# A change to a kernel

A Trainium2 kernel in Tile for eight cores. Each change is traced through the code before it is run; then its result is given, and at the end why.

## The inputs

From the reference program:

~~~python
D_MODEL = 1024
BATCH = 1
SEQ = 256
DEPTH = 1
PLE_DIM = 256
SGU_CHUNK = 128
SGU_GROUPS = 8
SGU_WIDTH = D_MODEL
SGU_GROUP_DIM = SGU_WIDTH // SGU_GROUPS
ATT_HEADS = 16
HEAD_DIM = 64
ATT_WIDTH = ATT_HEADS * HEAD_DIM
MOBA_BLOCK = 256
MOBA_TOPK = 3
Q_CHUNK = 64
REL_BUCKETS = 32
REL_MAX_DIST = 1024
D_FF = 4 * D_MODEL
EPS = 1e-6
SPLITS = (SGU_WIDTH, SGU_WIDTH, ATT_WIDTH, ATT_WIDTH, ATT_WIDTH, D_MODEL, D_MODEL)
IN_COLS = sum(SPLITS)
kernel_name = "hybrid_gmlp_moba_gated_block"
_gather_blocks = jax.vmap(jax.vmap(lambda blocks, idx: blocks[idx]))
_drawn_inputs = setup_float32
def setup_float32(seed: int = 0) -> dict:
    key = jax.random.key(0)
    ks = jax.random.split(key, 20)
    f32 = jnp.float32
    nrm = lambda k, shape, s: jax.random.normal(k, shape, f32) * s
    L = DEPTH
    return {
        "x": nrm(ks[0], (BATCH, SEQ, D_MODEL), 1.0),
        "p": nrm(ks[1], (DEPTH, BATCH, SEQ, PLE_DIM), 1.0),
        "norm_mix_g": 1.0 + nrm(ks[2], (L, D_MODEL), 0.05),
        "w_in": nrm(ks[3], (L, D_MODEL, IN_COLS), D_MODEL ** -0.5),
        "w_sgu_spatial": nrm(ks[4], (L, SGU_GROUPS, SGU_CHUNK, SGU_CHUNK), SGU_CHUNK ** -0.5),
        "b_sgu_spatial": 1.0 + nrm(ks[5], (L, SGU_GROUPS, SGU_CHUNK), 0.1),
        "ln_v_g": 1.0 + nrm(ks[6], (L, SGU_WIDTH), 0.05),
        "ln_v_b": nrm(ks[7], (L, SGU_WIDTH), 0.02),
        "rel_bias": nrm(ks[8], (REL_BUCKETS, ATT_HEADS), 0.5),
        "w_out": nrm(ks[9], (L, D_MODEL, D_MODEL), D_MODEL ** -0.5),
        "norm_ffn_g": 1.0 + nrm(ks[10], (L, D_MODEL), 0.05),
        "w_ff1": nrm(ks[11], (L, D_MODEL, D_FF), D_MODEL ** -0.5),
        "w_ff2": nrm(ks[12], (L, D_FF, D_MODEL), D_FF ** -0.5),
        "norm_ple_g": 1.0 + nrm(ks[13], (L, D_MODEL), 0.05),
        "w_ple_gate": nrm(ks[14], (L, D_MODEL, D_MODEL), D_MODEL ** -0.5),
        "w_ple_proj": nrm(ks[15], (L, PLE_DIM, D_MODEL), PLE_DIM ** -0.5),
        "norm_final_g": 1.0 + nrm(ks[16], (D_MODEL,), 0.05),
    }
def setup_float32(seed=0):
    import zlib
    import numpy as np
    out = dict(_drawn_inputs(seed))
    spreads = {}
    factors = {'ln_v_g': 4.606, 'ln_v_b': 8.0, 'norm_ple_g': 25.019}
    for name, (base, spread) in spreads.items():
        noise = np.random.default_rng([zlib.crc32(name.encode()), seed]).standard_normal(out[name].shape)
        drawn = base * np.exp(spread * noise) if base else spread * noise
        out[name] = __import__('jax').numpy.asarray(drawn.astype(out[name].dtype))
    for name, factor in factors.items():
        out[name] = (out[name] * factor).astype(out[name].dtype)
    return out
def setup_inputs():
    return {k: jnp.asarray(v).astype(jnp.bfloat16) for k, v in setup_float32(0).items()}
~~~

## The kernel

This version passes the check below.

~~~python
import numpy as np
import ml_dtypes
import concourse.bass as bass
from concourse import mybir
BF = mybir.dt.bfloat16
F32 = mybir.dt.float32
ALU = mybir.AluOpType
ACTF = mybir.ActivationFunctionType
AX = mybir.AxisListType
EngineType = mybir.EngineType
G = [list(range(8))]
EPS = 1e-6
NEG = -1e30
CORES = ("core_a", "core_b", "hbm")
def input_shard_spec():
    return {
        "w_sgu_spatial": (None, CORES, None, None),
        "b_sgu_spatial": (None, CORES, None),
        "ln_v_g": (None, CORES),
        "ln_v_b": (None, CORES),
        "rel_bias": (None, CORES),
        "w_out": (None, None, CORES),
        "norm_ffn_g": (None, CORES),
        "w_ff1": (None, None, CORES),
        "w_ff2": (None, CORES, None),
        "w_ple_proj": (None, None, CORES),
    }
def bucket_of(n):
    if n < 16:
        return n
    nf = np.float32(n)
    v = np.log(nf / np.float32(16)) / np.float32(np.log(64.0)) * np.float32(16)
    return min(16 + int(v), 31)
def consts():
    oh = np.zeros((33, 384), np.float32)
    for m in range(384):
        d = 255 - m
        oh[bucket_of(d) if d >= 0 else 32, m] = 1
    return oh
def kernel(tc, ins, outs):
    nc = tc.nc
    out = outs[0]
    oh_d = nc.inline_tensor(consts().astype(ml_dtypes.bfloat16), name="onehot_c")
    with (
        tc.sbuf_pool(name="sb", bufs=1) as sb,
        tc.psum_pool(name="pp", bufs=7) as pp,
        tc.manual_schedule(engines={EngineType.PE, EngineType.Activation, EngineType.DVE, EngineType.SP}),
    ):
        def ps(shape=(128, 512), dt=F32):
            return pp.tile(list(shape), dt, tag="ps", name="ps")
        def bcast(stream, out_ap, in_ap, **kw):
            with tc.collective(replica_groups=G, shared_outs=[out_ap], sems=1, stream=stream) as cc:
                (recv,) = cc.sems
                inc = cc.remote_dma_broadcast_einops(out_ap, in_ap, remote_sem=recv, **kw)
                cc.wait_inc(recv, inc, acquire=[out_ap])
        def after(dma, *insts):
            for i in insts:
                tc.add_manual_dep(dma.ins, i.ins.name,
                                  mybir.DependencyInfo(mybir.DependencyClass.Sync, mybir.DependencyReason.DATA),
                                  reason="queue order")
        xs = sb.tile([128, 2, 1024], BF, name="xs")
        ident = sb.tile([128, 128], BF, name="ident")
        vec = sb.tile([32, 128], BF, name="vec")
        tab = sb.tile([33, 2], BF, name="tab")
        oh = sb.tile([33, 384], BF, name="oh")
        jrev = sb.tile([128, 128], BF, name="jrev")
        sel = sb.tile([128, 2, 32], BF, name="sel")
        onesq = sb.tile([128, 128], BF, name="onesq")
        ws = sb.tile([128, 128], BF, name="ws")
        vec2 = sb.tile([32, 128], BF, name="vec2")
        bs = sb.tile([1, 128], BF, name="bs")
        lnb = sb.tile([1, 128], BF, name="lnb")
        grp = sb.tile([128, 128], F32, name="grp")
        pf = sb.tile([128, 2, 256], BF, name="pf")
        gf = sb.tile([128, 256], BF, name="gf")
        dum = sb.tile([128, 512], BF, name="dum")
        ones = sb.tile([1, 128], BF, name="ones")
        nc.vector.memset(vec[:], 0.0)
        nc.vector.memset(tab[32:33, :], NEG)
        nc.vector.memset(onesq[:], 1.0)
        nc.gpsimd.affine_select(ident[:], onesq[:], [[-1, 128]], ALU.is_equal, 0.0, base=0, channel_multiplier=1)
        nc.gpsimd.affine_select(jrev[:], onesq[:], [[1, 128]], ALU.is_equal, 0.0, base=-127, channel_multiplier=1)
        nc.vector.memset(dum[:], 0.0)
        nc.vector.memset(vec2[:], 0.0)
        nc.vector.memset(ones[:], 1.0)
        qT = sb.tile([128, 2, 256], BF, name="qT")
        nc.vector.memset(qT[:], 0.0)
        nc.vector.memset(sel[:], 0.0)
        dps = pp.tile([128, 512], F32, tag="dm", name="dm", bufs=1)
        def warm(n):
            for _ in range(n):
                nc.tensor.matmul(dps[:], dum[:, 0:128], dum[:], start=True, stop=True)
        nh = sb.tile([128, 2], F32, name="nh")
        nc.vector.memset(nh[:], -0.5)
        epst = sb.tile([128, 1], F32, name="epst")
        nc.vector.memset(epst[:], EPS)
        onesf = sb.tile([128, 128], F32, name="onesf")
        nc.gpsimd.memset(onesf[:], 1.0)
        def rsq(name, o, ms, n):
            t = sb.tile([128, n], F32, name=name + "_m")
            nc.vector.tensor_scalar(t[:], ms, EPS, None, ALU.add)
            nc.gpsimd.tensor_tensor(o, t[:], nh[:, 0:n], ALU.pow)
        pid_pe = nc.tensor.partition_id()
        warm(3)
        x0 = ins["x"][0]
        nc.sync.dma_start(out=xs[:, 0, :], in_=x0[0:128, :])
        nc.scalar.dma_start(out=xs[:, 1, :], in_=x0[128:256, :])
        nc.scalar.dma_start(out=vec[0:8, :], in_=ins["norm_mix_g"][0].rearrange("(k p) -> k p", p=128))
        pid = nc.sync.partition_id()
        gl = sb.tile([1, 1], F32, name="gl")
        nc.scalar.activation(gl[:], ones[0:1, 0:1], ACTF.Gelu_apprx_tanh)
        ssq = sb.tile([128, 4], F32, name="ssq")
        junk = sb.tile([128, 1024], BF, name="junk")
        junk2 = sb.tile([128, 1024], BF, name="junk2")
        dg = sb.tile([128, 2, 128], BF, name="dg")
        rx = sb.tile([128, 2], F32, name="rx")
        rxm = sb.tile([128, 2], F32, name="rxm")
        def sumsq(b):
            nc.scalar.activation(junk[:, 0:512], xs[:, b, 0:512], ACTF.Square, scale=1.0 / 32,
                                 accum_out=ssq[:, 2 * b:2 * b + 1])
            nc.vector.scalar_tensor_tensor(junk2[:, 0:512], xs[:, b, 512:1024], 1.0 / 1024, xs[:, b, 512:1024],
                                           ALU.mult, ALU.mult, accum_out=ssq[:, 2 * b + 1:2 * b + 2])
        wsrc = ins["w_in"][0].rearrange("(k p) (s r c) -> s p k r c", p=128, s=7, r=8)
        w = {}
        names = ["u", "v", "q", "k", "va", "ga", "gb"]
        wd = {}
        for nm in ["v", "k", "q", "va", "u", "ga", "gb"]:
            s = names.index(nm)
            w[nm] = sb.tile([128, 8, 128], BF, name="w_" + nm)
            src = wsrc[s, :, :, bass.ds(pid, 1), :].rearrange("p k r c -> p k (r c)")
            wd[nm] = nc.sync.dma_start(out=w[nm][:], in_=src)
            if nm == "v":
                nc.sync.dma_start(out=tab[0:32, :], in_=ins["rel_bias"][:, :])
                nc.sync.dma_start(out=oh[:], in_=oh_d[:, :])
            if nm == "q":
                hk = sb.tile([128, 2, 256], BF, name="hk")
                u_sb = sb.tile([2, 384], BF, name="u_sb")
                tps = [ps((128, 1024), BF) for _ in range(4)]
                vt_ps = ps((128, 1024), BF)
                u_ps = ps()
                def tr(b):
                    for k in range(8):
                        c0 = (k % 2) * 256 + b * 128
                        nc.tensor.transpose(tps[k // 2][:, c0:c0 + 128], xs[:, b, k * 128:(k + 1) * 128], ident[:])
                vT = sb.tile([128, 32], F32, name="vT")
                hT = sb.tile([128, 8, 256], BF, name="hT")
                def ev_dve(q):
                    nc.vector.tensor_tensor(hT[:, 2 * q:2 * q + 2, :],
                                            tps[q][:, 0:512].rearrange("p (k t) -> p k t", k=2),
                                            vT[:, 2 * q:2 * q + 2].unsqueeze(2).to_broadcast((128, 2, 256)), ALU.mult)
                def ev_act(q):
                    for k in (2 * q, 2 * q + 1):
                        c0 = (k % 2) * 256
                        nc.scalar.activation(hT[:, k, :], tps[q][:, c0:c0 + 256], ACTF.Copy, scale=vT[:, k:k + 1])
                tr(0)
                nc.tensor.transpose(vt_ps[:, 0:32], vec[:], ident[0:32, 0:32])
                tr(1)
                nc.tensor.matmul(u_ps[0:2, 0:384], tab[:], oh[:], start=True, stop=True)
                sumsq(0)
                sumsq(1)
                sq2 = ssq[:].rearrange("p (b z) -> p z b", z=2)
                nc.vector.scalar_tensor_tensor(rxm[:], sq2[:, 0, :], EPS, sq2[:, 1, :], ALU.add, ALU.add)
                irx = nc.gpsimd.tensor_tensor(rx[:], rxm[:], nh[:], ALU.pow)
                for dst, src in ((vec2[0:8, :], ins["norm_ple_g"][0].rearrange("(k p) -> k p", p=128)),
                                 (vec2[8:9, :], ins["norm_ffn_g"][:, :]), (vec2[9:10, :], ins["ln_v_g"][:, :]),
                                 (bs[:], ins["b_sgu_spatial"][0]), (lnb[:], ins["ln_v_b"][:, :])):
                    after(nc.gpsimd.dma_start(out=dst, in_=src), irx)
                nc.vector.tensor_copy(vT[:], vt_ps[:, 0:32])
                ev_act(1)
                ev_dve(0)
                nc.vector.tensor_copy(u_sb[:], u_ps[0:2, 0:384])
                ev_dve(2)
                ev_act(3)
                for b in range(2):
                    nc.vector.tensor_scalar(dg[:, b, :], ident[:], rx[:, b:b + 1], None, ALU.mult)
            if nm == "va":
                nc.sync.dma_start(out=ws[:], in_=ins["w_sgu_spatial"][0, 0])
                for h in range(2):
                    us = u_sb[h:h + 1, :]
                    hank = bass.AP(tensor=us.tensor, offset=us.offset, ap=[list(us.ap[0]), [1, 128], [1, 256]])
                    nc.sync.dma_start(out=hk[:, h, :], in_=hank)
        after(wd["va"], wd["v"])
        after(wd["u"], wd["k"])
        after(wd["ga"], wd["va"])
        after(wd["gb"], wd["va"])
        wo = sb.tile([128, 8, 128], BF, name="wo")
        wf1 = sb.tile([128, 8, 512], BF, name="wf1")
        wf2 = sb.tile([128, 4, 1024], BF, name="wf2")
        wg = sb.tile([128, 8, 1024], BF, name="wg")
        wp = sb.tile([128, 2, 128], BF, name="wp")
        dwo = nc.sync.dma_start(out=wo[:], in_=ins["w_out"][0].rearrange("(p k) n -> p k n", k=8))
        after(dwo, wd["u"])
        nc.sync.dma_start(out=pf[:], in_=ins["p"][0, 0].rearrange("(b p) c -> p b c", p=128))
        f1src = ins["w_ff1"][0].rearrange("(k p) n -> p k n", p=128)
        df1 = [nc.sync.dma_start(out=wf1[:, k0:k1, c0:c0 + 256], in_=f1src[:, k0:k1, c0:c0 + 256])
               for (k0, k1, c0) in ((0, 4, 0), (4, 8, 0), (0, 4, 256))]
        dwp = nc.sync.dma_start(out=wp[:], in_=ins["w_ple_proj"][0].rearrange("(p k) n -> p k n", k=2))
        df1.append(nc.sync.dma_start(out=wf1[:, 4:8, 256:512], in_=f1src[:, 4:8, 256:512]))
        f2src = ins["w_ff2"][0].rearrange("(k p) n -> p k n", p=128)
        df2 = [nc.sync.dma_start(out=wf2[:, k, c0:c1], in_=f2src[:, k, c0:c1])
               for (k, c0, c1) in ((0, 0, 512), (0, 512, 1024), (1, 0, 1024), (2, 0, 1024), (3, 0, 1024))]
        kord = (0, 2, 4, 6, 1, 3, 5, 7)
        dwg = [nc.sync.dma_start(out=wg[:, h:h + 1, :],
                                 in_=ins["w_ple_gate"][0, h * 128:(h + 1) * 128, :].rearrange("(k p) n -> p k n", p=128))
               for h in kord[0:6]]
        dgf = nc.sync.dma_start(
            out=gf[:],
            in_=ins["norm_final_g"].rearrange("(j c) -> j c", j=4).unsqueeze(1).to_broadcast((4, 32, 256)))
        dwg += [nc.sync.dma_start(out=wg[:, h:h + 1, :],
                                  in_=ins["w_ple_gate"][0, h * 128:(h + 1) * 128, :].rearrange("(k p) n -> p k n", p=128))
                for h in kord[6:8]]
        after(df1[0], wd["ga"])
        def projT(nm, h):
            t = ps()
            for k in range(8):
                nc.tensor.matmul(t[:, 0:256], w[nm][:, k, :], h[:, k, :], start=(k == 0), stop=(k == 7))
            return t
        def projN(nm, h):
            t = ps()
            for b in range(2):
                for k in range(8):
                    nc.tensor.matmul(t[:, b * 128:(b + 1) * 128], h[:, k, b * 128:(b + 1) * 128], w[nm][:, k, :],
                                     start=(k == 0), stop=(k == 7))
            return t
        v_ps = ps()
        rb_ps = ps()
        for b in range(2):
            for k in range(8):
                nc.tensor.matmul(v_ps[:, b * 128:(b + 1) * 128], hT[:, k, b * 128:(b + 1) * 128], w["v"][:, k, :],
                                 start=(k == 0), stop=(k == 7))
            if b == 0:
                nc.tensor.matmul(rb_ps[:, 0:256], onesq[:], dg[:].rearrange("p b c -> p (b c)"), start=True, stop=True)
        rb = sb.tile([128, 256], BF, name="rb")
        nc.vector.tensor_copy(rb[:], rb_ps[:, 0:256])
        h2 = sb.tile([128, 8, 256], BF, name="h2")
        def norm_h(q):
            nc.vector.tensor_tensor(h2[:, 2 * q:2 * q + 2, :], hT[:, 2 * q:2 * q + 2, :],
                                    rb[:].unsqueeze(1).to_broadcast((128, 2, 256)), ALU.mult)
        for q in range(4):
            norm_h(q)
        vg = sb.tile([128, 2, 128], F32, name="vg")
        for b in range(2):
            nc.scalar.activation(vg[:, b, :], v_ps[:, b * 128:(b + 1) * 128], ACTF.Gelu_apprx_tanh, scale=rx[:, b:b + 1])
        wsm = sb.tile([128, 128], BF, name="wsm")
        nc.gpsimd.affine_select(wsm[:], ws[:], [[-1, 128]], ALU.is_ge, 0.0, base=0, channel_multiplier=1)
        k_ps = projT("k", hT)
        kT = sb.tile([128, 256], BF, name="kT")
        st = sb.tile([128, 2, 6], F32, name="st")
        for b in range(2):
            nc.vector.bn_stats(st[:, b, :], vg[:, b, :])
        sta = sb.tile([128, 8, 12], F32, name="sta")
        bcast("e0", sta[:], st[:].rearrange("p b c -> p (b c)"), repeat="R p f -> S p R f")
        nc.vector.tensor_tensor(kT[:], k_ps[:, 0:256], rb[:], ALU.mult)
        q_ps = projT("q", h2)
        ex = sb.tile([1, 1], F32, name="ex")
        nc.scalar.activation(ex[:], vg[0:1, 0, 0:1], ACTF.Exp)
        nc.scalar.activation(qT[64:128, 1, :], q_ps[64:128, 0:256], ACTF.Copy, scale=0.125)
        nc.scalar.activation(qT[0:64, 0, :], q_ps[0:64, 0:256], ACTF.Copy, scale=0.125)
        mx = sb.tile([128, 4], F32, name="mx")
        e = sb.tile([128, 2, 384], BF, name="e")
        den = sb.tile([128, 4], F32, name="den")
        rden = sb.tile([128, 4], F32, name="rden")
        pn = [sb.tile([128, 2, (i + 1) * 128], BF, name=f"pn{i}") for i in range(2)]
        cols = [(0, 128), (128, 384)]
        va_ps = projN("va", h2)
        va = sb.tile([128, 2, 128], BF, name="va")
        nc.scalar.activation(va[:].rearrange("p b c -> p (b c)"), va_ps[:, 0:256], ACTF.Copy, scale=0.5)
        s_pss = [ps() for _ in range(2)]
        def scores(i):
            c0, c1 = cols[i]
            n = c1 - c0
            s_ps = s_pss[i]
            for h in range(2):
                nc.tensor.matmul(s_ps[:, h * n:(h + 1) * n], qT[:, h, i * 128:(i + 1) * 128], kT[:, 0:n],
                                 start=(h == 0), stop=False, skip_group_check=True)
            for h in range(2):
                nc.tensor.matmul(s_ps[:, h * n:(h + 1) * n], jrev[:], hk[:, h, 256 - n:256], start=False, stop=(h == 1),
                                 skip_group_check=True)
            nc.vector.tensor_reduce(mx[:, 2 * i:2 * i + 2], s_ps[:, 0:2 * n].rearrange("p (h n) -> p h n", h=2),
                                    AX.X, ALU.max, negate=True)
        def exps(i, h):
                c0, c1 = cols[i]
                n = c1 - c0
                s_ps = s_pss[i]
                nc.scalar.activation(e[:, h, c0:c1], s_ps[:, h * n:(h + 1) * n], ACTF.Exp,
                                     bias=mx[:, 2 * i + h:2 * i + h + 1], accum_out=den[:, 2 * i + h:2 * i + h + 1])
        scores(0)
        scores(1)
        wt_ps = ps((128, 1024), BF)
        nc.tensor.transpose(wt_ps[:, 0:128], wsm[:], ident[:])
        u_ps2 = projT("u", h2)
        exps(0, 0)
        exps(0, 1)
        exps(1, 0)
        usq = sb.tile([128, 256], F32, name="usq")
        nc.scalar.activation(usq[:], u_ps2[:, 0:256], ACTF.Square)
        exps(1, 1)
        wsT = sb.tile([128, 128], BF, name="wsT")
        nc.vector.tensor_copy(wsT[:], wt_ps[:, 0:128])
        vT2 = sb.tile([128, 32], F32, name="vT2")
        g3h = sb.tile([128, 8], F32, name="g3h")
        mv = sb.tile([128, 2, 2], F32, name="mv")
        for b in range(2):
            nc.vector.bn_aggr(mv[:, b, :], sta[:, :, b * 6:(b + 1) * 6])
        rv = sb.tile([128, 2], F32, name="rv")
        rsq("rv", rv[:], mv[:, :, 1], 2)
        def norm_p(i):
            c0, c1 = cols[i]
            nc.vector.reciprocal(rden[:, 2 * i:2 * i + 2], den[:, 2 * i:2 * i + 2])
            for h in range(2):
                nc.vector.tensor_scalar(pn[i][:, h, :], e[:, h, c0:c1], rden[:, 2 * i + h:2 * i + h + 1], None, ALU.mult)
        norm_p(0)
        uz = sb.tile([128, 256], F32, name="uz")
        nc.vector.scalar_tensor_tensor(uz[:], usq[:], 1.0 / 0.044715, u_ps2[:, 0:256], ALU.add, ALU.mult)
        vh = sb.tile([128, 2, 128], BF, name="vh")
        for b, eng in ((1, nc.gpsimd), (0, nc.vector)):
            eng.tensor_scalar(vh[:, b, :], vg[:, b, :], mv[:, b, 0:1], rv[:, b:b + 1], ALU.subtract, ALU.mult)
        norm_p(1)
        p2_ps = ps()
        nc.tensor.matmul(p2_ps[0:1, 128:256], onesq[:, 0:1], wsT[:], start=True, stop=True)
        rs = sb.tile([1, 128], BF, name="rs")
        nc.scalar.activation(rs[:], p2_ps[0:1, 128:256], ACTF.Copy)
        vt2_ps = ps((128, 1024), BF)
        nc.tensor.transpose(vt2_ps[:, 0:32], vec2[:], ident[0:32, 0:32])
        nc.scalar.activation(vT2[:], vt2_ps[:, 0:32], ACTF.Copy)
        pT = [sb.tile([128, 2, (i + 1) * 128], BF, name=f"pT{i}") for i in range(2)]
        pT_ps = []
        def trP(i):
            t = ps((128, 1024), BF)
            for h in range(2):
                for z in range(i + 1):
                    c0 = (h * (i + 1) + z) * 128
                    nc.tensor.transpose(t[:, c0:c0 + 128], pn[i][:, h, z * 128:(z + 1) * 128], ident[:])
            pT_ps.append(t)
        def evP(i):
            nc.scalar.activation(pT[i][:].rearrange("p h c -> p (h c)"), pT_ps[i][:, 0:256 * (i + 1)], ACTF.Copy)
        ga_ps = ps()
        for k in range(8):
            if k == 4:
                trP(0)
            nc.tensor.matmul(ga_ps[:, 0:256], w["ga"][:, k, :], h2[:, k, :], start=(k == 0), stop=(k == 7))
        m_ps = ps()
        nc.tensor.matmul(m_ps[:, 256:384], lnb[:], rs[:], start=True, stop=False)
        nc.tensor.matmul(m_ps[:, 256:384], ones[:], bs[:], start=False, stop=True)
        for b in range(2):
            nc.tensor.matmul(m_ps[:, b * 128:(b + 1) * 128], vh[:, b, :], wsT[:], start=True, stop=True)
        uth = sb.tile([128, 256], F32, name="uth")
        ta = sb.tile([128, 256], F32, name="ta")
        evP(0)
        nc.scalar.activation(uth[:], uz[:], ACTF.Tanh, scale=0.7978845608028654 * 0.044715)
        nc.scalar.activation(ta[:], ga_ps[:, 0:256], ACTF.Tanh, scale=0.5)
        p2 = sb.tile([128, 128], F32, name="p2")
        nc.scalar.activation(p2[:], m_ps[:, 256:384], ACTF.Copy)
        ug = sb.tile([128, 256], F32, name="ug")
        nc.vector.scalar_tensor_tensor(ug[:], uth[:], 1.0, u_ps2[:, 0:256], ALU.add, ALU.mult)
        mm = sb.tile([128, 2, 128], F32, name="mm")
        tgu = sb.tile([128, 256], F32, name="tgu")
        aa = sb.tile([128, 256], F32, name="aa")
        tb = sb.tile([128, 2, 128], F32, name="tb")
        bbm = sb.tile([128, 2, 128], F32, name="bbm")
        mg = [sb.tile([128, 128], BF, name=f"mg{b}") for b in range(2)]
        img = []
        def f_y(b, y_ps):
            for h in range(2):
                yo = y_ps[64 * h:64 * h + 64, 0:128]
                for z in range(b + 1):
                    nc.tensor.matmul(yo, va[:, z, 64 * h:64 * h + 64], pT[b][:, h, z * 128:(z + 1) * 128],
                                     start=(z == 0), stop=(z == b))
        def f_mm(b):
            nc.vector.scalar_tensor_tensor(mm[:, b, :], m_ps[:, b * 128:b * 128 + 128], vT2[:, 9:10], p2[:],
                                           ALU.mult, ALU.add)
        def f_tgu(b):
            bc = slice(b * 128, b * 128 + 128)
            nc.vector.scalar_tensor_tensor(tgu[:, bc], ta[:, bc], 1.0, ug[:, bc], ALU.add, ALU.mult)
        for b in range(2):
            bc = slice(b * 128, b * 128 + 128)
            gb_ps = ps()
            y_ps = ps()
            if b == 0:
                f_y(0, y_ps)
            for k in range(8):
                nc.tensor.matmul(gb_ps[:, 0:128], w["gb"][:, k, :], h2[:, k, bc], start=(k == 0), stop=(k == 7))
            if b == 0:
                trP(1)
            else:
                f_y(1, y_ps)
            if b == 0:
                f_tgu(0)
                f_mm(0)
                f_tgu(1)
            iaa = nc.vector.scalar_tensor_tensor(aa[:, bc], mm[:, b, :], 0.25, tgu[:, bc], ALU.mult, ALU.mult)
            nc.scalar.activation(tb[:, b, :], gb_ps[:, 0:128], ACTF.Tanh, scale=0.5)
            if b == 0:
                evP(1)
            nc.vector.scalar_tensor_tensor(bbm[:, b, :], tb[:, b, :], 1.0, y_ps[:, 0:128], ALU.add, ALU.mult)
            img.append(nc.vector.tensor_tensor(mg[b][:], bbm[:, b, :], aa[:, bc], ALU.add))
            if b == 0:
                f_mm(1)
        after(dwp, img[0])
        after(df1[3], iaa)
        mga = [sb.tile([128, 8, 128], BF, name=f"mga{b}") for b in range(2)]
        for b in range(2):
            bcast(f"e1_{b}", mga[b][:], mg[b][:], repeat="R (a b) f -> S (R a) b f", sizes={"b": 8})
        x1_ps = [ps() for _ in range(2)]
        for b in range(2):
            nc.tensor.matmul(x1_ps[b][:, 0:128], xs[:, b, bass.ds(pid_pe * 128, 128)], ident[:], start=True, stop=False)
        pt_ps = ps((128, 1024), BF)
        for kk in range(2):
            for b in range(2):
                nc.tensor.transpose(pt_ps[:, (2 * kk + b) * 128:(2 * kk + b + 1) * 128],
                                    pf[:, b, :].rearrange("p (c k) -> p k c", k=2)[:, kk, :], ident[:])
        pT2 = sb.tile([128, 2, 256], BF, name="pT2")
        nc.vector.tensor_copy(pT2[:].rearrange("p a b -> p (a b)"), pt_ps[:, 0:512])
        warm(3)
        xr = sb.tile([128, 8, 2, 2, 16], BF, name="xr")
        xg = [sb.tile([128, 128], BF, name=f"xg{b}") for b in range(2)]
        xga = [sb.tile([128, 8, 128], BF, name=f"xga{b}") for b in range(2)]
        ixg = []
        for b in range(2):
            for k in range(8):
                nc.tensor.matmul(x1_ps[b][:, 0:128], wo[:, k, :], mga[b][:, k, :], start=False, stop=(k == 7))
            ixg.append(nc.vector.tensor_scalar(xg[b][:], x1_ps[b][:, 0:128], vT2[:, 8:9], None, ALU.mult))
            nc.scalar.activation(xr[:, :, 0, b, :], x1_ps[b][:, 0:128].rearrange("p (a s) -> p s a", s=8), ACTF.Copy)
            bcast(f"e2_{b}", xga[b][:], xg[b][:], repeat="R p f -> S p R f")
        nc.vector.tensor_scalar(g3h[:], vT2[:, 0:8], 0.5, None, ALU.mult)
        g16 = sb.tile([128, 16], F32, name="g16")
        nc.vector.tensor_reduce(g16[:], ident[:].rearrange("p (r c) -> p c r", c=16), AX.X, ALU.add)
        for b in range(2):
            nc.vector.tensor_copy(sel[:, b, 16 * b:16 * b + 16], g16[:])
        g32 = sb.tile([128, 32], F32, name="g32")
        nc.vector.tensor_reduce(g32[:], ident[:].rearrange("p (r c) -> p c r", c=32), AX.X, ALU.add)
        nc.vector.tensor_scalar(grp[:].rearrange("p (r c) -> p r c", c=32), g32[:].unsqueeze(1).to_broadcast((128, 4, 32)),
                                1.0 / 1024, None, ALU.mult)
        pj_ps = ps()
        for kk in range(2):
            nc.tensor.matmul(pj_ps[:, 0:256], wp[:, kk, :], pT2[:, kk, :], start=(kk == 0), stop=(kk == 1))
        nc.scalar.activation(xr[:, :, 1, :, :].rearrange("p s b a -> p s (b a)"),
                             pj_ps[:, 0:256].rearrange("p (a s) -> p s a", s=8), ACTF.Copy, scale=0.5)
        after(df2[0], ixg[0])
        after(df2[1], ixg[1])
        chain = [*df2[2:], *dwg]
        for d, e in zip(chain[4:9], (chain[0], chain[1], chain[2], chain[3], chain[4])):
            after(d, e)
        xra = sb.tile([128, 8, 64], BF, name="xra")
        bcast("e2b", xra[:], xr[:].rearrange("p s z b a -> p s (z b a)"), rearrange="R P S F -> S P R F")
        warm(3)
        act = sb.tile([128, 4, 2, 128], BF, name="act")
        for b in range(2):
            for g in range(2):
                f = ps()
                for i in range(2):
                    m = 2 * g + i
                    for k in range(8):
                        nc.tensor.matmul(f[:, i * 128:(i + 1) * 128], wf1[:, k, m * 128:(m + 1) * 128], xga[b][:, k, :],
                                         start=(k == 0), stop=(k == 7))
                if (b, g) == (1, 1):
                    sqx = sb.tile([128, 8, 32], BF, name="sqx")
                    nc.vector.tensor_tensor(sqx[:], xra[:, :, 0:32], xra[:, :, 0:32], ALU.mult)
                r = sb.tile([128, 256], F32, name=f"r{b}{g}")
                nc.scalar.activation(r[:], f[:, 0:256], ACTF.Relu)
                nc.vector.tensor_tensor(act[:, 2 * g:2 * g + 2, b, :], r[:].rearrange("p (m t) -> p m t", m=2),
                                        f[:, 0:256].rearrange("p (m t) -> p m t", m=2), ALU.mult)
        r3 = []
        for b in range(2):
            f2 = sb.tile([128, 4, 256], BF, name=f"f2_{b}")
            rr = sb.tile([128, 4, 256], BF, name=f"r3_{b}")
            r3.append(rr)
            for n in range(4):
                f = ps()
                for m in range(4):
                    nc.tensor.matmul(f[:, 0:256], act[:, m, b, :], wf2[:, m, n * 256:(n + 1) * 256],
                                     start=(m == 0), stop=(m == 3))
                if (b, n) == (0, 0):
                    bc_ps = ps()
                    for k in range(8):
                        nc.tensor.matmul(bc_ps[:, 0:32], onesq[:], sqx[:, k, :], start=(k == 0), stop=(k == 7))
                if n % 2 == 0:
                    i2 = nc.vector.tensor_copy(f2[:, n, :], f[:, 0:256])
                    if (b, n) == (1, 2):
                        after(dgf, i2)
                else:
                    nc.scalar.activation(f2[:, n, :], f[:, 0:256], ACTF.Copy)
                if b == 0 and n % 2 == 1 or b == 1 and n > 0:
                    h = slice(n, n + 1) if b == 1 and n > 1 else slice(n - 1, n + 1)
                    bcast(f"e3_{b}{n}", rr[:, h, :], f2[:, h, :], rearrange="R (a S) c d -> S (R a) c d")
                if (b, n) == (0, 0):
                    trow = sb.tile([128, 2, 32], F32, name="trow")
                    nc.vector.tensor_scalar(trow[:, 0, :], bc_ps[:, 0:32], 1.0 / 1024, EPS, ALU.mult, ALU.add)
                    nc.vector.reciprocal(trow[:, 1, :], trow[:, 0, :])
                    x1d = sb.tile([128, 8, 32], BF, name="x1d")
                    nc.vector.tensor_tensor(x1d[:], xra[:, :, 0:32],
                                            trow[:, 0, :].unsqueeze(1).to_broadcast((128, 8, 32)), ALU.mult)
                if (b, n) == (0, 2):
                    r1 = sb.tile([128, 1], F32, name="r1")
                    r1j = sb.tile([128, 32], F32, name="r1j")
                    nc.vector.scalar_tensor_tensor(r1j[:], trow[:, 1, :], 1.0, g32[:], ALU.mult, ALU.mult,
                                                   accum_out=r1[:])
                    rg = sb.tile([128, 8, 32], F32, name="rg")
                    nc.vector.tensor_tensor(rg[:], g3h[:].unsqueeze(2).to_broadcast((128, 8, 32)),
                                            trow[:, 1, :].unsqueeze(1).to_broadcast((128, 8, 32)), ALU.mult)
        fT_ps = ps()
        ff_ps = ps()
        def red_t(b, k):
            nc.tensor.matmul(fT_ps[:, k * 32:(k + 1) * 32], r3[b][:, k // 2, (k % 2) * 128:(k % 2) * 128 + 128],
                             sel[:, b, :], start=(b == 0 and k == 0), stop=False, skip_group_check=True)
        def red_n(b, j):
            nc.tensor.matmul(ff_ps[32 * j:32 * j + 32, 0:256], sel[:, b, :], r3[b][:, j, :],
                             start=(b == 0), stop=(b == 1), skip_group_check=True)
        def regroup(t, src, c, only):
            for R in range(8):
                j = R // 2
                c0 = (R % 2) * 128
                nc.tensor.matmul(t[32 * j:32 * j + 32, c0:c0 + 128], src[:, R, c:c + 32], ident[:],
                                 start=only, stop=only, skip_group_check=True)
        for k in range(8):
            red_t(0, k)
        for j in range(4):
            red_n(0, j)
        nc.tensor.matmul(fT_ps[:, 0:256], ident[:], x1d[:].rearrange("p k t -> p (k t)"), start=False, stop=False,
                         skip_group_check=True)
        regroup(ff_ps, x1d, 0, False)
        warm(2)
        for k in range(8):
            red_t(1, k)
        for j in range(4):
            red_n(1, j)
        pjr_ps = ps()
        regroup(pjr_ps, xra, 32, True)
        x2T = sb.tile([128, 8, 32], BF, name="x2T")
        nc.vector.tensor_tensor(x2T[:].rearrange("p k t -> p (k t)"), fT_ps[:, 0:256],
                                rg[:].rearrange("p k t -> p (k t)"), ALU.mult)
        x2b = sb.tile([128, 256], BF, name="x2b")
        s2 = sb.tile([128, 1], F32, name="s2")
        nc.scalar.activation(junk2[:, 0:256], ff_ps[:, 0:256], ACTF.Square, scale=r1, accum_out=s2[:])
        pj = sb.tile([128, 256], BF, name="pj")
        nc.scalar.activation(pj[:], pjr_ps[:, 0:256], ACTF.Copy)
        nc.scalar.activation(x2b[:], ff_ps[:, 0:256], ACTF.Copy, scale=r1)
        g_ps = ps()
        for i, k in enumerate(kord):
            if i == 2:
                sp2 = ps()
                nc.tensor.matmul(sp2[:, 0:1], grp[:], s2[:], start=True, stop=True)
            for j in range(4):
                nc.tensor.matmul(g_ps[32 * j:32 * j + 32, 0:256], x2T[:, k, :],
                                 wg[:, k, j * 256:(j + 1) * 256], start=(k == 0), stop=(k == 7), skip_group_check=True)
        rs3 = sb.tile([128, 1], F32, name="rs3")
        rsq("rs3", rs3[:], sp2[:, 0:1], 1)
        px = sb.tile([128, 256], BF, name="px")
        nc.vector.tensor_tensor(px[:], x2b[:], pj[:], ALU.add)
        tg = sb.tile([128, 256], BF, name="tg")
        nc.scalar.activation(tg[:], g_ps[:, 0:256], ACTF.Tanh, scale=rs3[:])
        nc.scalar.preload_act_table_set("natural_log_exp_and_others")
        gp = sb.tile([128, 256], BF, name="gp")
        nc.vector.tensor_tensor(gp[:], tg[:], pj[:], ALU.mult)
        x3 = sb.tile([128, 256], BF, name="x3")
        nc.vector.tensor_tensor(x3[:], gp[:], px[:], ALU.add)
        s3 = sb.tile([128, 1], F32, name="s3")
        nc.vector.scalar_tensor_tensor(junk[:, 0:256], x3[:], 1.0, x3[:], ALU.mult, ALU.mult, accum_out=s3[:])
        x3g = sb.tile([128, 256], F32, name="x3g")
        nc.vector.tensor_tensor(x3g[:], x3[:], gf[:], ALU.mult)
        sp3 = ps()
        nc.tensor.matmul(sp3[:, 0:1], grp[:], s3[:], start=True, stop=True)
        ln3 = sb.tile([128, 1], F32, name="ln3")
        nc.scalar.activation(ln3[:], sp3[:, 0:1], ACTF.Ln, bias=epst[:])
        rs4 = sb.tile([128, 1], F32, name="rs4")
        nc.scalar.activation(rs4[:], ln3[:], ACTF.Exp, scale=-0.5)
        o = sb.tile([128, 256], BF, name="o")
        nc.vector.tensor_scalar(o[:], x3g[:], rs4[:], None, ALU.mult)
        oa = sb.tile([128, 8, 256], BF, name="oa")
        for j in range(4):
            sl = slice(32 * j, 32 * j + 32)
            bcast(f"e4_{j}", oa[sl, :, :], o[sl, :], repeat="R p f -> S p R f")
            (nc.sync, nc.scalar, nc.sync, nc.gpsimd)[j].dma_start(
                out=out[0][:, j * 256:(j + 1) * 256].rearrange("(t r) c -> t r c", r=8), in_=oa[sl, :, :])
~~~

## The check

Each version is built for the chip and then run in the instruction-level simulator with its race detector on. The run must end, and the outputs must be finite and agree with the reference within bounds. A version can fail by a data race, a semaphore race, a deadlock, NaN or inf, wrong values, a read of memory that it has not written, or a refusal by the build. The simulator fills memory that was never written with NaN and refuses most reads of bytes that still belong to an earlier tile. Tile gives a tile its slot at its first write; tiles of one tag take their slots in the order in which the code first writes them, while other ready work may be reordered; a deadlock over slots is found when the kernel is built.

## Change 1, to the kernel above

~~~diff
--- before.py
+++ after.py
@@ -2,6 +2,7 @@
 import ml_dtypes
 import concourse.bass as bass
 from concourse import mybir
+from concourse.replica_groups import get_hbm_peer
 BF = mybir.dt.bfloat16
 F32 = mybir.dt.float32
 ALU = mybir.AluOpType
@@ -53,6 +54,14 @@
                 (recv,) = cc.sems
                 inc = cc.remote_dma_broadcast_einops(out_ap, in_ap, remote_sem=recv, **kw)
                 cc.wait_inc(recv, inc, acquire=[out_ap])
+        def swap(stream, outs2, in_ap):
+            with tc.collective(replica_groups=G, shared_outs=[outs2], sems=1, stream=stream) as cc:
+                (recv,) = cc.sems
+                for arm in tc.SwitchCoreId([EngineType.Pool], n=128):
+                    peer = get_hbm_peer(arm.pa)
+                    cc.remote_dma(outs2[:, arm.logical % 2, :], in_ap, remote_sem=recv, pid=peer.peer_pid,
+                                  routing_id=peer.peer_routing_id, dma_engine_mask=peer.peer_dma_mask)
+                cc.wait_inc(recv, 16, acquire=[outs2])
         def after(dma, *insts):
             for i in insts:
                 tc.add_manual_dep(dma.ins, i.ins.name,
@@ -83,8 +92,6 @@
         nc.vector.memset(dum[:], 0.0)
         nc.vector.memset(vec2[:], 0.0)
         nc.vector.memset(ones[:], 1.0)
-        qT = sb.tile([128, 2, 256], BF, name="qT")
-        nc.vector.memset(qT[:], 0.0)
         nc.vector.memset(sel[:], 0.0)
         dps = pp.tile([128, 512], F32, tag="dm", name="dm", bufs=1)
         def warm(n):
@@ -101,6 +108,7 @@
             nc.vector.tensor_scalar(t[:], ms, EPS, None, ALU.add)
             nc.gpsimd.tensor_tensor(o, t[:], nh[:, 0:n], ALU.pow)
         pid_pe = nc.tensor.partition_id()
+        par_dve = nc.vector.partition_id() & 1
         warm(3)
         x0 = ins["x"][0]
         nc.sync.dma_start(out=xs[:, 0, :], in_=x0[0:128, :])
@@ -124,15 +132,20 @@
         w = {}
         names = ["u", "v", "q", "k", "va", "ga", "gb"]
         wd = {}
-        for nm in ["v", "k", "q", "va", "u", "ga", "gb"]:
-            s = names.index(nm)
-            w[nm] = sb.tile([128, 8, 128], BF, name="w_" + nm)
-            src = wsrc[s, :, :, bass.ds(pid, 1), :].rearrange("p k r c -> p k (r c)")
+        wpair = ins["w_in"][0].rearrange("(k p) c -> p k c", p=128)
+        for nm in ["v", "qk", "va", "u", "ga", "gb"]:
+            if nm == "qk":
+                w[nm] = sb.tile([128, 8, 256], BF, name="w_" + nm)
+                src = wpair[:, :, bass.ds(pid * 128 + (pid & 1) * 896 + 2048, 256)]
+            else:
+                s = names.index(nm)
+                w[nm] = sb.tile([128, 8, 128], BF, name="w_" + nm)
+                src = wsrc[s, :, :, bass.ds(pid, 1), :].rearrange("p k r c -> p k (r c)")
             wd[nm] = nc.sync.dma_start(out=w[nm][:], in_=src)
             if nm == "v":
                 nc.sync.dma_start(out=tab[0:32, :], in_=ins["rel_bias"][:, :])
                 nc.sync.dma_start(out=oh[:], in_=oh_d[:, :])
-            if nm == "q":
+            if nm == "qk":
                 hk = sb.tile([128, 2, 256], BF, name="hk")
                 u_sb = sb.tile([2, 384], BF, name="u_sb")
                 tps = [ps((128, 1024), BF) for _ in range(4)]
@@ -180,7 +193,7 @@
                     hank = bass.AP(tensor=us.tensor, offset=us.offset, ap=[list(us.ap[0]), [1, 128], [1, 256]])
                     nc.sync.dma_start(out=hk[:, h, :], in_=hank)
         after(wd["va"], wd["v"])
-        after(wd["u"], wd["k"])
+        after(wd["u"], wd["qk"])
         after(wd["ga"], wd["va"])
         after(wd["gb"], wd["va"])
         wo = sb.tile([128, 8, 128], BF, name="wo")
@@ -243,19 +256,28 @@
             nc.scalar.activation(vg[:, b, :], v_ps[:, b * 128:(b + 1) * 128], ACTF.Gelu_apprx_tanh, scale=rx[:, b:b + 1])
         wsm = sb.tile([128, 128], BF, name="wsm")
         nc.gpsimd.affine_select(wsm[:], ws[:], [[-1, 128]], ALU.is_ge, 0.0, base=0, channel_multiplier=1)
-        k_ps = projT("k", hT)
-        kT = sb.tile([128, 256], BF, name="kT")
+        def projH(half):
+            t = ps()
+            for k in range(8):
+                nc.tensor.matmul(t[:, 0:256], w["qk"][:, k, bass.ds(half * 128, 128)], hT[:, k, :],
+                                 start=(k == 0), stop=(k == 7))
+            return t
+        par = pid_pe & 1
+        qk = sb.tile([128, 2, 256], BF, name="qk")
+        snd = sb.tile([128, 256], BF, name="snd")
+        t_ps = projH(1 - par)
         st = sb.tile([128, 2, 6], F32, name="st")
         for b in range(2):
             nc.vector.bn_stats(st[:, b, :], vg[:, b, :])
         sta = sb.tile([128, 8, 12], F32, name="sta")
         bcast("e0", sta[:], st[:].rearrange("p b c -> p (b c)"), repeat="R p f -> S p R f")
-        nc.vector.tensor_tensor(kT[:], k_ps[:, 0:256], rb[:], ALU.mult)
-        q_ps = projT("q", h2)
+        nc.vector.scalar_tensor_tensor(snd[:], t_ps[:, 0:256], 0.125 ** 0.5, rb[:], ALU.mult, ALU.mult)
+        swap("qk", qk[:], snd[:])
+        o_ps = projH(par)
+        nc.vector.scalar_tensor_tensor(qk[:, bass.ds(par_dve, 1), :].rearrange("p o t -> p (o t)"), o_ps[:, 0:256],
+                                       0.125 ** 0.5, rb[:], ALU.mult, ALU.mult)
         ex = sb.tile([1, 1], F32, name="ex")
         nc.scalar.activation(ex[:], vg[0:1, 0, 0:1], ACTF.Exp)
-        nc.scalar.activation(qT[64:128, 1, :], q_ps[64:128, 0:256], ACTF.Copy, scale=0.125)
-        nc.scalar.activation(qT[0:64, 0, :], q_ps[0:64, 0:256], ACTF.Copy, scale=0.125)
         mx = sb.tile([128, 4], F32, name="mx")
         e = sb.tile([128, 2, 384], BF, name="e")
         den = sb.tile([128, 4], F32, name="den")
@@ -271,7 +293,8 @@
             n = c1 - c0
             s_ps = s_pss[i]
             for h in range(2):
-                nc.tensor.matmul(s_ps[:, h * n:(h + 1) * n], qT[:, h, i * 128:(i + 1) * 128], kT[:, 0:n],
+                nc.tensor.matmul(s_ps[:, h * n:(h + 1) * n],
+                                 qk[64 * h:64 * h + 64, 0, i * 128:(i + 1) * 128], qk[64 * h:64 * h + 64, 1, 0:n],
                                  start=(h == 0), stop=False, skip_group_check=True)
             for h in range(2):
                 nc.tensor.matmul(s_ps[:, h * n:(h + 1) * n], jrev[:], hk[:, h, 256 - n:256], start=False, stop=(h == 1),
@@ -519,7 +542,6 @@
         nc.tensor.matmul(fT_ps[:, 0:256], ident[:], x1d[:].rearrange("p k t -> p (k t)"), start=False, stop=False,
                          skip_group_check=True)
         regroup(ff_ps, x1d, 0, False)
-        warm(2)
         for k in range(8):
             red_t(1, k)
         for j in range(4):
~~~

### Trace

1. Hunks in order.
 - Import of `get_hbm_peer`.
 - New `swap`: a collective with one semaphore and one remote DMA per arm of a core switch on Pool.
 - `qT` (1024 B per partition) and its memset go.
 - `par_dve` is a parity value for DVE.
 - `wd`/`w`: the tiles "q" and "k" (2048 B each) become "qk" [128, 8, 256] (4096 B), read through `wpair` at a register offset. `tps` and the other tiles of that block now follow "qk".
 - `after(wd["u"], wd["qk"])`.
 - `k_ps`, `q_ps`, `kT` and the ACT evictions become `t_ps`, `o_ps`, `snd` (512 B), `qk` (1024 B), `projH` and `swap`.
 - `scores`: the operands become 64-partition slices of `qk`.
 - One `warm(2)` goes.

2. Weight columns. The offset is `pid * 128 + (pid & 1) * 896 + 2048`, width 256. Section q starts at 2*1024 = 2048 and k at 3072. pid 0: 2048..2304, q of groups 0 and 1. pid 1: 128+896+2048 = 3072, k of groups 0 and 1. pid 4: 2560, q of groups 4 and 5. pid 7: 896+896+2048 = 3840..4096, k of groups 6 and 7. All lie inside 7168 columns. An even core holds q of the pair and an odd core holds k.

3. Halves. `projH(1 - par)` gives the peer's half and `projH(par)` the core's own. Even core: `t_ps` is q of group pid+1, sent into `outs2[:, 0, :]` of the peer; `o_ps` is its own q, written at `qk[:, par_dve]` = slot 0. Odd core: it sends k of group pid-1 into slot 1 and keeps its own k in slot 1. So each core ends with q in slot 0 and k in slot 1. This needs the HBM peer to be the core whose pid differs in bit 0. The shard axes end with "hbm", which fits, and the Trainium skill pairs NC0+NC1, NC2+NC3. The inside of `get_hbm_peer` is not printed.

4. Scaling. Before, q used `h2` (already multiplied by the norm) with 0.125, and k used `hT` times `rb`. Now both use `hT`, times `rb`, times `0.125 ** 0.5`. The product of the two carries 0.125. `rb` is [128, 256] with tokens on the free axis, matching `t_ps[:, 0:256]`. The values agree up to rounding.

5. Are `snd` and `qk` written before they are read? `snd` is written whole by DVE before `swap`. The remote half of `qk` comes from the peer and is acquired by `cc.wait_inc(recv, 16, acquire=[outs2])`. The local half follows on DVE, touching an acquired buffer, so it is ordered after the arrival. `scores` read both slots afterwards. The old `qT` memset supplied zeros for the unused 64 rows; the new slices read only the head's 64 rows, so no zero is missing. The increment of 16 matches one DMA's full count; the unseen body of `remote_dma` is taken at that.

6. Could the swap deadlock? On DVE the order is bn_stats, `snd`, then the write of `qk` that waits for the peer. The peer's send needs its own `snd`, which stands before its own wait. On PE, `t_ps` precedes `o_ps`, and neither needs the swap. PE stops at `scores(0)` for `qk`, after everything that feeds the sends. There is no ring. The "e0" broadcast needs `st`, also earlier on DVE.

7. PSUM slots. `t_ps` and `o_ps` take the turns of `k_ps` and `q_ps`, two tiles for two. `o_ps` is now released by a DVE instruction that waits for the swap; the swap needs no PSUM slot after `t_ps`. `va_ps`, the two score tiles, `wt_ps` and `u_ps2` follow as before. No slot cycle appears.

8. Operand rules. `scalar_tensor_tensor` takes one PSUM tensor and SBUF `rb`, which is legal on DVE. Its output is bf16 in SBUF. SBUF net: -1024 (`qT`) -512 (`kT`) +1024 (`qk`) +512 (`snd`), so no growth. `projT` is still used with "u", and `w["u"]` exists; no printed use of `w["q"]` or `w["k"]` remains.

9. `scores` on PE. For i = 0, n = 128: h = 0 takes lhsT `qk[0:64, 0, 0:128]` and rhs `qk[0:64, 1, 0:128]`, writing `s_ps[:, 0:128]`. Then h = 1 takes partitions 64..127 and writes `s_ps[:, 128:256]`. For i = 1, n = 256: columns 0:256 and 256:512. Both outputs of one `s_ps` cover all 128 partitions, so all four quadrants, of one 2 KiB bank. K = 64 at partition 0 and at partition 64 are different row groups of one tiling mode.

10. Does anything order the two matmuls beyond the PE queue? No wait stands between the two trips of `for h in range(2)`, and no instruction either. The Trainium skill's page on TensorE states that matmuls sliced into distinct row groups run concurrently, starting about 4 ns apart. Program order of starts therefore does not separate their writes. Its PSUM page states that different row tiles may not access one bank at the same time, that software must synchronise them, and that 4 or more fp32 columns raise a collision. Here there are 128 and 256 columns each.

11. Does Tile close it? Two TensorE instructions on one bank of one tile get queue order only, which suffices except across row tiles. Separate PSUM tiles per row tile would close it, and `s_ps` is one tile. Before the change the lhsT `qT[:, h, ...]` had all 128 rows with zero padding, so both matmuls used the full array and were serial. That protection left with the padding.

12. Are there like pairs in the passing code? `f_y` and `regroup` use K = 128 with different output partitions, i.e. column tiles, which may share a bank. `lnb` and `ones` both start at row 0. The pair in `scores` is the first with different row tiles in one bank.

13. Accumulation bits. `start=(h == 0)` clears the bank and h = 1 overwrites clear columns; `jrev` then adds. In serial execution the values are right, so only the overlap is at fault.

14. The removed `warm(2)` wrote only `dps` from `dum`, and nothing reads `dps`. It carries no wait that data depends on.

15. Weighing: the exchange, its offsets and its order hold on the printed lines, though the remote helper is partly unseen. The definite defect is two unsynchronised row tiles writing one bank in `scores(0)`, on every core and every schedule. A PSUM bank conflict is expected to be reported there first. The remaining doubt is whether the race detector models overlap of matmuls on the same engine.

Verdict before the run: it fails with a data race (chance of passing: 33 in 100).

### Result

The version failed with a data race.

~~~text
concourse.bass_interp.WorkerRaceCondition: Worker process crashed during simulation: 1 (exit code 1), 2 (exit code 1), 4 (exit code 1), 5 (exit code 1), 6 (exit code 1)
Worker 1 raised bass_rust.PsumBankConflict: PSUM bank conflict (core 0): PE WRITE(ps_469) and the earlier PE WRITE(ps_469) both use PSUM bank 5, partitions 0-31, and nothing orders them: the earlier instruction is PE instruction #142 and engine PE is only synchronized with PE instructions through #108. PSUM collision: two Tensor Engine matmuls from different row tiles (stationary operands at SBUF partitions 0 and 64, tiling mode 64x128) write the same PSUM bank quadrant (partitions 0-127 and 0-127) without ordering. The PE array runs different row tiles of one tiling mode concurrently; on trn2 [cut]
Prior Instruction I-471 :  PE Matmult out=[dt.float32@ps_469_set:[[512, 128], [1, 128]]] in=[dt.bfloat16@qk_278_set+256:[[512, 64], [1, 128]], dt.bfloat16@qk_278_set:[[512, 64], [1, 128]]] start_tensor_calc=True stop_tensor_calc=False tile_size=(64, 128) tile_position=(0, 0) ldweights=False  layer=timed_kernel
Current Instruction I-472 :  PE Matmult out=[dt.float32@ps_469_set+128:[[512, 128], [1, 128]]] in=[dt.bfloat16@qk_278_set+33024:[[512, 64], [1, 128]], dt.bfloat16@qk_278_set+32768:[[512, 64], [1, 128]]] start_tensor_calc=False stop_tensor_calc=False tile_size=(64, 128) tile_position=(64, 0) ldweights=False  update:S[PE_88]+=2 layer=timed_kernel
Prior Instruction Traceback:
File "kernel.py", line 310, in kernel
scores(0)
File "kernel.py", line 296, in scores
nc.tensor.matmul(s_ps[:, h * n:(h + 1) * n],
~~~

## Trying a fix

Steps 9 to 11 found this fault. The printed I-471 and I-472 are the h = 0 and h = 1 matmuls of `scores(0)`, at tile positions (0, 0) and (64, 0), both writing `ps_469` in bank 5. A repair must give each row tile its own bank; grouping both query blocks by head does so with the same two tiles.

~~~diff
--- before.py
+++ after.py
@@ -292,19 +292,17 @@
             c0, c1 = cols[i]
             n = c1 - c0
-            s_ps = s_pss[i]
             for h in range(2):
-                nc.tensor.matmul(s_ps[:, h * n:(h + 1) * n],
+                nc.tensor.matmul(s_pss[h][:, c0:c1],
                                  qk[64 * h:64 * h + 64, 0, i * 128:(i + 1) * 128], qk[64 * h:64 * h + 64, 1, 0:n],
-                                 start=(h == 0), stop=False, skip_group_check=True)
+                                 start=True, stop=False, skip_group_check=True)
             for h in range(2):
-                nc.tensor.matmul(s_ps[:, h * n:(h + 1) * n], jrev[:], hk[:, h, 256 - n:256], start=False, stop=(h == 1),
+                nc.tensor.matmul(s_pss[h][:, c0:c1], jrev[:], hk[:, h, 256 - n:256], start=False, stop=True,
                                  skip_group_check=True)
-            nc.vector.tensor_reduce(mx[:, 2 * i:2 * i + 2], s_ps[:, 0:2 * n].rearrange("p (h n) -> p h n", h=2),
-                                    AX.X, ALU.max, negate=True)
+            for h in range(2):
+                nc.vector.tensor_reduce(mx[:, 2 * i + h:2 * i + h + 1], s_pss[h][:, c0:c1],
+                                        AX.X, ALU.max, negate=True)
         def exps(i, h):
                 c0, c1 = cols[i]
-                n = c1 - c0
-                s_ps = s_pss[i]
-                nc.scalar.activation(e[:, h, c0:c1], s_ps[:, h * n:(h + 1) * n], ACTF.Exp,
+                nc.scalar.activation(e[:, h, c0:c1], s_pss[h][:, c0:c1], ACTF.Exp,
                                      bias=mx[:, 2 * i + h:2 * i + h + 1], accum_out=den[:, 2 * i + h:2 * i + h + 1])
         scores(0)
~~~

Each bank now sees one 64-row tile position, plus full-array `jrev` matmuls. Each tile uses 384 of 512 columns, and a second `start=True` clears bits but keeps block 0's scores. Tile count stays at two; later release after `exps(1, h)` forms no slot cycle. The remaining risks are how 64-row and 128-row modes are ordered within one bank, and a fault in the exchange that the crash hid. The first seems unlikely, since the message speaks of one tiling mode. Chance of passing: 77 in 100.

The patched version passed the check.

The run confirms that one bank per head removes the conflict and that values, exchange and PSUM slots pass; the version was not run on a chip. This cures the fault. It gives up an overlap: both query blocks of a head now share a bank, so `scores(1)` waits for the maxima of `scores(0)`, and `exps(0, h)` waits for `scores(1)`. The unpadded operands stay. The code shows no other such pair. The words "A repair must give each row tile its own bank" are too strict: the first kernel, whose padded operands span all 128 rows, wrote both heads into one bank and passed.

## Why change 1 failed

The deciding rule stands in the Trainium skill's PSUM page: writes from different row tiles of one tiling mode into one bank × quadrant collide when they overlap, and software must keep them apart. Tile adds only queue order directly between two TensorE writes to one tile. Before the change the zero-padded `qT` gave both matmuls all 128 rows. A chip would be harmed: the page measures error 1004 at 4 or more columns per matmul.

The trace in hindsight. The forecast was right. Steps 9 to 11 decided it, and they hold. The result settles step 15's "remaining doubt": the checker does model overlap of matmuls on one engine. Step 15's "on every core" follows from the code, which is common to all cores; the message lists five crashed workers and prints the conflict of one of them, worker 1. Step 3 left the inside of `get_hbm_peer` open and step 5 took the body of `remote_dma` as given. The patched version keeps `swap` as it was, with its count of 16, and passes.

To carry over. When a change cuts zero-padded matmul operands down to their live rows, check whether matmuls whose operands lie in different row tiles of one tiling mode now write one quadrant of a PSUM bank with only queue order between them; queue order on the Tensor Engine does not separate row tiles of one tiling mode.
